# A change to a kernel

A Trainium2 kernel in raw Bass. Each change is traced through the code before it is run; then its result is given, and at the end why.

## The inputs

From the reference program:

~~~python
D_MODEL = 2048
BATCH = 1
SEQ = 256
DEPTH = 2
N_A_LAYERS = DEPTH // 2
N_B_LAYERS = DEPTH - N_A_LAYERS
S5_WIDTH = D_MODEL
S5_GROUP = 16
S5_GROUPS = S5_WIDTH // S5_GROUP
S5_STATE = 64
DT_MIN = 1e-3
DT_MAX = 1e-1
FOX_HEAD_DIM = 128
FOX_HEADS = D_MODEL // FOX_HEAD_DIM
FOX_WIDTH = FOX_HEADS * FOX_HEAD_DIM
Q_BLOCK = 128
RMS_EPS = 1e-6
NEG_INF = -1e30
F32 = jnp.float32
CHUNK = 64
EPS = 1e-6
NEG_INF_2 = -1e30
ROPE_BASE = 10000.0
RET_HEADS = 8
RET_DK = 128
RET_DV = 256
RET_QK_W = RET_HEADS * RET_DK
RET_V_W = RET_HEADS * RET_DV
MLA_HEADS = 16
MLA_Q_RANK = 512
MLA_KV_RANK = 512
MLA_NOPE = 128
MLA_ROPE = 64
MLA_DV = 128
MLA_V_W = MLA_HEADS * MLA_DV
N_BRANCH = 2
IN_SPLITS = (RET_QK_W, RET_QK_W, RET_V_W, RET_V_W, MLA_Q_RANK, MLA_KV_RANK, MLA_ROPE, MLA_V_W, N_BRANCH * D_MODEL)
D_IN = 2 * RET_QK_W + 2 * RET_V_W + MLA_Q_RANK + MLA_KV_RANK + MLA_ROPE + MLA_V_W + N_BRANCH * D_MODEL
_drawn_inputs = setup_inputs
def setup_inputs(seed=0):
    out = dict(first_inputs(seed))
    for name, value in second_inputs(seed + 1).items():
        if name != "x":
            out[name + "_2"] = value
    return out
def setup_inputs(seed=0):
    import zlib
    import numpy as np
    out = dict(_drawn_inputs(seed))
    spreads = {}
    factors = {'s5_a_re': 8.0,
     's5_b_glu': 8.0,
     'kv_norm': 3.648,
     'b_mod_2': 8.0,
     'g_norm_2': 8.0,
     'g_cq_2': 8.0,
     'g_ckv_2': 8.0,
     'w_uq_2': 5.787,
     'g_final_2': 2.82}
    for name, (base, spread) in spreads.items():
        noise = np.random.default_rng([zlib.crc32(name.encode()), seed]).standard_normal(out[name].shape)
        drawn = base * np.exp(spread * noise) if base else spread * noise
        out[name] = __import__('jax').numpy.asarray(drawn.astype(out[name].dtype))
    for name, factor in factors.items():
        out[name] = (out[name] * factor).astype(out[name].dtype)
    return out
~~~

## The kernel

This version passes the check below. Parts that the changes do not touch are left out, as marked.

~~~python
from contextlib import ExitStack
import math
import numpy as np
import concourse.bass as bass
from concourse import mybir
F32 = mybir.dt.float32
F32R = mybir.dt.float32r
I32 = mybir.dt.int32
ALU = mybir.AluOpType
ACT = mybir.ActivationFunctionType
AXX = mybir.AxisListType.X
P = 128
T = 256
D = 2048
KT = D // P
EPS = 1e-6
NEG = -1e30
GC, NS = 16, 64
PAIRS = D // GC // 2
CH = 4
NCH = T // CH
SG = 4
# ... lines 23 to 57 left out
for _l in range(2):
    VEC_AT[f"b_mod{_l}"] = KT * len(VECS) + 48 * _l
    VEC_AT[f"g_cq{_l}"] = KT * len(VECS) + 96 + 8 * _l
    VEC_AT[f"g_ckv{_l}"] = KT * len(VECS) + 96 + 8 * _l + 4
NVEC = KT * len(VECS) + 112
MAGIC = 1.5 * 2.0 ** 23
PI = float(np.float32(3.1415925))
TWO_PI_1 = 6.28125
# ... lines 66 to 72 stand in the diff
         [(f"{n}{l}", g) for l in range(2) for n, g in
          (("pre_l", 4), ("cq", 1), ("ckv", 1), ("mlagated", 4), ("retgated", 4), ("merged", 4))]
def running(pairs):
# ... lines 76 to 82 left out
SPLIT_BEFORE = running(SPLITS)
# ... lines 84 to 88 left out
def hybrid_program(nc, x_t, x_p, wstream, modstream, vecs, s5_adt, s5_b, s5_c, s5_cbd, s5_skip, fox_bf, positions,
                   eye, rope_inv, rope_swap, masks, decay, out):
    K = 1024
    BASE, TOP = 16512, 229344
    with ExitStack() as ctx:
        used = [BASE]
        def at(name, shape, dt, off):
            assert off + 4 * int(np.prod(shape[1:])) <= TOP, (name, off)
            return nc.alloc_sbuf_tensor_at(name, shape, dt, offset=off)
        def take(nbytes):
            o = used[0]
# ... lines 100 to 110 stand in the diff
        whi = [at(f"whi{i}", [P, BW], F32R, o_hi + i * 8 * K) for i in range(SPL)]
        wlo = [at(f"wlo{i}", [P, BW], F32R, o_lo + i * 8 * K) for i in range(SPL)]
        modw = [at(f"modw{i}", [P, MODW], F32, o_mod + i * 4 * K) for i in range(2)]
        modacc = at("modacc", [P, MODW], F32, o_macc)
        w1, w2, w3 = (at(f"w{i + 1}", [P, KT, T], F32, o_w[i]) for i in range(3))
        stg = at("stg", [P, 2, 4, T], F32, o_stg)
        ident = at("ident", [P, P], F32, take(512))
        part = at("part", [P, P], F32, take(512))
        ones_1 = at("ones_1", [P, 1], F32, take(32))
# ... lines 120 to 126 stand in the diff
        gsc = at("gsc", [P, KT], F32, take(64))
# ... lines 128 to 134 stand in the diff
        sm = [at(f"sm{i}", [P, PAIRS], F32, o_w[2] + K + i * 256) for i in range(12)]
        s5c = at("s5c", [P, 16, PAIRS], F32, o_trig)
        s5braw = [at(f"s5braw{i}", [P, 2, PAIRS // SG, GC], F32, o_w[2] + 12 * K + i * 2 * K) for i in range(2)]
        cbd = at("cbd", [P, 2, PAIRS // SG, 2 * GC], F32, o_w[2] + 28 * K)
# ... lines 139 to 155 stand in the diff
        smx = at("smx", [P, 2, 384], F32, o_stg)
        ptx = at("ptx", [P, 2, 384], F32, o_stg + 3 * K)
        vtx = at("vtx", [P, 2, T], F32, o_stg + 6 * K)
        rvt = at("rvt", [P, 2, 2, T], F32, o_stg + 3 * K)
        cqr = at("cqr", [P, 4, T], F32, o_cr)
        ckr = at("ckr", [P, 4, T], F32, o_cr + 4 * K)
        cqs = at("cqs", [P, 4, 2, T], F32R, o_h)
        cks = at("cks", [P, 4, 2, T], F32R, o_h + 8 * K)
        qkv_b = at("qkv_b", [P, 12, T], F32, o_cr)
        stg_tiles = at("stg_tiles", [P, 8, T], F32, o_stg)
        zsig = at("zsig", [P, 4, T], F32, o_cr + 6 * K)
        angs = [at(f"angs{i}", [P, T], F32, o_stg + i * K) for i in range(4)]
# ... lines 168 to 174 stand in the diff
            if name not in sems:
                sems[name] = ctx.enter_context(nc.semaphore(name))
            return sems[name]
# ... lines 178 to 196 left out
        def group(buf):
            return lambda g: buf[:, 4 * g:4 * g + 4, :]
        def vcol(name):
            return lambda i: vec[:, VEC_AT[name] + i:VEC_AT[name] + i + 1]
        def stg_half(g):
            return stg[:, g % 2, :, :]
# ... lines 203 to 208 left out
            def link(ins):
                n[0] += 1
                ins.then_inc(s, 1)
                eng.wait_ge(s, n[0])
# ... lines 213 to 241 left out
        def pieces(key, j):
# ... lines 243 to 245 left out
            first, last = key[1][:2] == "uq" and j == 0, key[1][:3] == "ukv" and j == nb - 1
# ... lines 247 to 251 left out
        def by_pair(first, ps, each):
            ap = s5c[:, first:first + 2, ps] if each else s5c[:, first:first + 1, ps]
            n = ps.stop - ps.start
            return ap.rearrange("p r (m c) -> p r m c", c=1).to_broadcast([P, 2, n, GC])
        def twice(ap):
# ... lines 257 to 264 stand in the diff
        def _(sp):
            sp.dma_start(adt[:, :, :], s5_adt).then_inc(sem("adt_loaded"), 16)
            for g in range(4):
                sp.dma_start(h[:, 4 * g:4 * g + 4, :], x_p[:, 4 * g:4 * g + 4, :]).then_inc(x_loaded[g], 16)
            for dst, src in ((vec[:, :], vecs), (ident[:, :], eye), (swaps[:, :, :], rope_swap), (invf[:, :], rope_inv),
                             (bfv[:, :], fox_bf)):
                sp.dma_start(dst, src).then_inc(params_loaded, 16)
            for n in range(2):
                sp.dma_start(raw[n][:, :], wstream[n]).then_inc(raw_loaded[n], 16)
            sp.dma_start(skipd[:, :, :], s5_skip).then_inc(sem("skip_loaded"), 16)
# ... lines 275 to 289 left out
            sp.dma_start(out, w1[:, :, :]).then_inc(sem("result_stored"), 16)
            sp.wait_ge(sem("result_stored"), 16)
        @block.gpsimd
# ... lines 293 to 299 stand in the diff
                if g + 1 < SG:
                    pool.wait_ge(sem("s5_w0"), g)
                    pool.dma_start(s5braw[(g + 1) % 2][:, :, :, :], s5_b[:, :, group_pairs(g + 1), :]
                                   ).then_inc(sem(f"b_again{g - 1}"), 16)
                pool.wait_ge(sem("k_done"), 4 * g)
# ... lines 305 to 311 stand in the diff
                pool.dma_start(modw[s][:, :], src).then_inc(mod_loaded[s], 16)
            for c in range(len(MOD_JOBS)):
                if c == 0:
# ... lines 315 to 321 left out
        def _(act):
            link = linked(act, "act_step")
            def split_hi(n, s):
                slot = s % RAW
                act.wait_ge(raw_loaded[slot], n * 4 + (16 - 4 * slot))
                act.activation(whi[s % SPL][:, :], raw[slot][:, :], ACT.Copy).then_inc(w_hi_done, 1)
# ... lines 328 to 333 left out
            def project(key, side=None):
                b0 = JOBS[key][0]
                def one(j, s):
                    piece, whole = pieces(key, j)
                    for t, par, _, q in tiles_of(key, j, s):
# ... lines 339 to 344 left out
                        if positive(j, t - 1):
                            act.wait_ge(acc_summed, t - 1)
                        act.activation(acctmp[:, par % 2, :], acc[par % 2][:, T:2 * T], ACT.Copy).then_inc(acc_low_copied, 1)
# ... lines 348 to 354 left out
                    act.wait_ge(sem("v_ready"), CH)
# ... lines 356 to 371 left out
            def split_x(name, src, dst, tiles):
                if tiles:
                    act.wait_ge(acc_done, tiles)
                for g in range(SPLIT_GROUPS[name]):
                    if name in STAGED_BEFORE:
                        act.wait_ge(x_staged, STAGED_BEFORE[name] + g + 1)
                    act.activation(dst[:, 4 * g:4 * g + 4, 0, :], src(g), ACT.Copy).then_inc(x_hi_done, 1)
# ... lines 379 to 382 left out
            def attend_slot(a0, k, heads):
                if k + 1 < heads:
                    i, a = k + 1, a0 + k + 1
                    act.wait_ge(sem("att_max"), a + 1)
                    for n, (lo, hi) in enumerate(((0, 128), (128, 384))):
                        last = act.activation(smx[:, i % 2, lo:hi], smx[:, i % 2, lo:hi], ACT.Exp,
                                              bias=stat[:, i % 2, 2 + n:3 + n], accum_out=stat[:, i % 2, 4 + n:5 + n])
                    last.then_inc(sem("att_exp"), 1)
                if 0 <= k - 1 < heads:
# ... lines 392 to 396 left out
                    act.activation(vtx[:, i % 2, :], bank[3][:, 0:256], ACT.Copy).then_inc(sem("att_copied"), 1)
# ... lines 398 to 404 left out
            for g in range(4):
                act.wait_ge(x_loaded[g], 16)
                act.activation(group(w1)(g), group(h)(g), ACT.Square).then_inc(sem("pre0_square"), 1)
            act.wait_ge(params_loaded, 80)
            act.wait_ge(sem("pre0_square"), 4)
            for k in range(KT):
                last = act.activation(h[:, k, :], h[:, k, :], ACT.Copy, scale=vcol("norm_pre0")(k))
                if k % 4 == 3:
                    last.then_inc(sem("x_scaled"), 1)
            root("pre0")
            split_hi(0, 0)
            split_x("pre0", stg_half, xs, 0)
# ... lines 417 to 425 stand in the diff
                    act.wait_ge(sem("y_done"), 2 * g + b + 1)
                    k = 4 * g + 2 * b
                    act.activation(w1[:, k:k + 2, :], bank[4 + b][:, :].rearrange("p (a t) -> p a t", a=2), ACT.Copy
                                   ).then_inc(sem("y_copied"), 1)
            def take_b(g, i):
                d, r = divmod(i, 2)
                act.wait_ge(sem("b_turned"), 8 * g + i + 1)
                src = bank[4 + i % 2][:, :].rearrange("p (k n) -> p k n", k=4)
                for m in range(2):
                    last = act.activation(bt[:, d, r, :, 64 * m:64 * m + 64], src[:, :, 64 * m:64 * m + 64], ACT.Copy,
                                          scale=half_mask(m))
                last.then_inc(sem("bt_ready"), 1)
            def take_k(g):
                act.wait_ge(sem("k_done"), 4 * (g + 1))
                src = bank[2][:, :].rearrange("p (d k c) -> p d k c", d=CH, k=4)
                for m in range(2):
                    c = slice(GC * m, GC * m + GC)
                    last = act.activation(kc[:, g, :, :, c], src[:, :, :, c], ACT.Copy, scale=half_mask(m))
                last.then_inc(sem("k_copied"), 1)
            def spread_k(g):
# ... lines 446 to 448 left out
                else:
                    act.wait_ge(sem("k_copied"), SG)
                for j in range(4):
                    rows = slice(32 * j, 32 * j + 32)
                    last = act.activation(k128[rows, :, :, rows], kc[rows, g, :, :, :], ACT.Copy)
                last.then_inc(sem("k_spread"), 1)
            def keep_states(b):
# ... lines 456 to 462 stand in the diff
                if i == 0 and g:
                    take_e(g - 1)
# ... lines 465 to 469 left out
            def z_side(j):
                if j == 0:
                    take_e(SG - 1)
                if 1 <= j <= SG:
# ... lines 474 to 520 stand in the diff
                for i in range(4 * g, 4 * g + 4):
                    last = act.activation(w3[:, i, :], w3[:, i, :], ACT.Sigmoid, bias=vcol("b_glu")(i))
                last.then_inc(sem("glu_gate"), 1)
            def glu_side(j):
                if j < 4:
                    if j >= 2:
                        act.wait_ge(sem("z_used"), j - 1)
                    act.activation(stg_half(j), group(w2)(j), ACT.Sigmoid).then_inc(sem("z_gate"), 1)
# ... lines 529 to 535 left out
            for g in range(4):
# ... lines 537 to 539 left out
                act.activation(stg_half(g), group(h)(g), ACT.Square).then_inc(sq_done, 1)
# ... lines 541 to 543 left out
            act.wait_ge(x_lo_done, SPLIT_BEFORE["kv"] + 4)
# ... lines 545 to 554 left out
            def forget(j):
                if j == 0:
                    act.wait_ge(sem("forget_in"), 1)
                    link(act.activation(fcum[0:FOX_H, 1, :], fcum[0:FOX_H, 0, :], ACT.Abs))
                    act.activation(fcum[0:FOX_H, 1, :], fcum[0:FOX_H, 1, :], ACT.Exp, scale=-1.0).then_inc(sem("forget_exp"), 1)
# ... lines 560 to 691 left out
        def _(dve):
# ... lines 693 to 750 left out
            def split_x(name, src, dst, g):
                dve.wait_ge(x_hi_done, SPLIT_BEFORE[name] + g + 1)
                dve.tensor_tensor(out=dst[:, 4 * g:4 * g + 4, 1, :], in0=src(g), in1=dst[:, 4 * g:4 * g + 4, 0, :].bitcast(F32),
                                  op=ALU.subtract).then_inc(x_lo_done, 1)
# ... lines 755 to 794 left out
            def tt(out_, a, b, op):
                return dve.tensor_tensor(out=out_, in0=a, in1=b, op=op)
# ... lines 797 to 861 left out
            for g in range(5):
                if g < 4:
                    dve.wait_ge(sem("x_scaled"), g + 1)
                    if g >= 2:
                        dve.wait_ge(x_lo_done, SPLIT_BEFORE["pre0"] + g - 1)
                    tt(stg_half(g), group(h)(g), bcast(rstd[:, :], 4), ALU.mult).then_inc(x_staged, 1)
# ... lines 868 to 873 left out
            def first_power(g):
# ... lines 875 to 879 left out
                else:
                    dve.wait_ge(x_lo_done, SPLIT_BEFORE["pre0"] + 4)
# ... lines 882 to 884 left out
            def next_power(g, d):
                ps = group_pairs(g)
                if d == 1 and g:
                    dve.wait_ge(sem("k_done"), 4 * g)
# ... lines 889 to 896 left out
            def carry_constants():
# ... lines 898 to 904 left out
                link(tt(S[5], S[0], S[2], ALU.mult))
                tt(C[7], S[3], S[4], ALU.subtract)
# ... lines 907 to 925 stand in the diff
                if j == 8:
                    output_power(1)
                if i == 1:
                    next_power(g, 2)
                if i == 2:
                    next_power(g, 3)
                    if g + 1 < SG:
                        first_power(g + 1)
# ... lines 934 to 959 stand in the diff
                tt(hcross, cross, prev[:, ::-1, :], ALU.mult).then_inc(scanned, 1)
# ... lines 961 to 1023 stand in the diff
                tt(group(w1)(g), group(w1)(g), group(w3)(g), ALU.mult).then_inc(x_staged, 1)
            def glu_side(j):
# ... lines 1026 to 1033 stand in the diff
                    glu_mul(j // 4 - 1)
            project((None, "glu"), lambda j: tile(w3, j), side=glu_side)
            glu_mul(3)
# ... lines 1037 to 1039 left out
            project((None, "s5out"), lambda j: tile(w3, j).rearrange("p (c s) -> p s c", s=CH),
                    turn=lambda ap: ap.rearrange("p (s c) -> p s c", s=CH))
# ... lines 1042 to 1062 left out
            def forget(j):
                if j == 0:
                    dve.tensor_scalar(F[0], krope[0:FOX_H, :], bfv[:, :], None, ALU.add).then_inc(sem("forget_in"), 1)
                    dve.wait_ge(sem("forget_exp"), 1)
                    dve.tensor_scalar(F[1], F[1], 1.0, None, ALU.add).then_inc(sem("forget_1p"), 1)
# ... lines 1068 to 1234 left out
        def _(pe):
# ... lines 1236 to 1328 left out
            def kernels(g, d):
# ... lines 1330 to 1336 left out
                for k in range(4):
                    for r in range(2):
                        for j in range(4):
                            at_k = (4 * d + k) * 2 * GC
                            mm = pe.matmul(bank[2][32 * j:32 * j + 32, at_k:at_k + 2 * GC],
                                           wgen[d % 2][:, r, 4 * k + j, :, :].rearrange("q a c -> q (a c)"),
                                           cbd[:, r, 4 * k + j, :], start=(r == 0), stop=(r == 1 and d > 0),
                                           skip_group_check=True)
                            if k == 3 and r == 1 and 0 < d:
                                mm.then_inc(sem("k_done") if d == CH - 1 else sem("k_half"), 1)
                    if d == 0:
                        for j in range(4):
                            mm = pe.matmul(bank[2][32 * j:32 * j + 32, at_k:at_k + 2 * GC], ident[:, 32 * j:32 * j + 32],
# ... lines 1350 to 1352 left out
            def ends(g):
                pe.wait_ge(acc_summed, 4 * g + 4)
                pe.wait_ge(sem("bt_ready"), 8 * (g + 1))
                pe.wait_ge(sem("k_copied"), g + 1)
                for k in range(4):
                    for r in range(2):
                        at_k = (2 * k + r) * NCH
                        for s in range(CH):
                            for j in range(4):
                                rows = slice(32 * j, 32 * j + 32)
                                mm = pe.matmul(bank[j][:, at_k:at_k + NCH], bt[rows, CH - 1 - s, r, k, :],
                                               w1[rows, 4 * g + k, s * NCH:(s + 1) * NCH], start=(s == 0), stop=(s == CH - 1))
                                if k == 3 and r == 1 and s == CH - 1:
                                    mm.then_inc(sem("e_done"), 1)
            def within(g):
                pe.wait_ge(sem("k_spread"), g + 1)
                pe.wait_ge(sem("y_copied"), 2 * g)
                for k in range(4):
                    at_k = k % 2 * T
                    for d in range(CH):
                        mm = pe.matmul(bank[4 + k // 2][:, at_k + NCH * d:at_k + T], k128[:, d, k, :], w1[:, 4 * g + k, 0:T - NCH * d],
                                       start=(d == 0), stop=(d == CH - 1), skip_group_check=True)
                    if k % 2:
                        mm.then_inc(sem("y_done"), 1)
            def u_side(j):
# ... lines 1378 to 1380 left out
                if j == 0:
                    pe.wait_ge(params_loaded, 80)
# ... lines 1383 to 1389 left out
            def z_side(j):
                if j == 0:
                    ends(SG - 1)
# ... lines 1393 to 1428 stand in the diff
            pe.wait_ge(ms_ready, NORM_NO["post0"] + 1)
            rms("mid", stg_half)
            project((None, "k"), xs, fresh="kv")
# ... lines 1432 to 1436 left out
            def fox_scores(i, b):
                sel = ident[:, i:i + 1]
                for n, (lo, m) in enumerate(((0, P), (P, T))):
# ... lines 1440 to 1442 left out
                    mm = pe.matmul(o, sel.to_broadcast([P, P]), fcum[:, 4, 0:m], start=False, stop=True)
# ... lines 1444 to 1453 left out
            for l in range(2):
# ... lines 1455 to 1459 left out
                def rope_side(j):
                    if j % 2:
                        u = j // 2
                        if u == 0:
                            pe.wait_ge(acc_summed, JOBS[(l, "rv")][1])
# ... lines 1465 to 1468 left out
                def ret_score(i):
# ... lines 1470 to 1477 left out
                    for m in range(2):
                        for e in range(2):
                            mm = pe.transpose(bank[2 + i % 2][:, m * T + e * P:m * T + (e + 1) * P],
# ... lines 1481 to 1507 left out
                def norm_side(j):
# ... lines 1509 to 1517 left out
                    for a in range(2):
                        for e in range(2):
                            mm = pe.matmul(b[:, a * T:(a + 1) * T], part[:, :], src[:, 2 * a + e, :],
# ... lines 1521 to 1526 left out
                def mg_side(j):
                    if j == 1:
                        rms(f"ckv{l}", lambda g: stg_half(0))
                    if j == 2:
                        pe.wait_ge(acc_summed, JOBS[(l, "mg")][1])
# ... lines 1532 to 1534 left out
                def mla_scores(i, b):
                    g, m = divmod(i, HG)
                    if m == 0:
                        pe.wait_ge(acc_summed, JOBS[(l, f"ukv{g}")][1] + 8)
                        pe.wait_ge(rope_done, ROPE_L * l + 11 + 2 * g)
                    half = slice(64 * (m % 2), 64 * (m % 2) + 64)
                    for n, (lo, w) in enumerate(((0, P), (P, T))):
                        o = b[:, lo:lo + w]
                        pe.matmul(o, head_tile(g, m)[:, n * P:(n + 1) * P], head_tile(g, 6 + m)[:, 0:w], start=True, stop=False)
                        mm = pe.matmul(o, head_tile(g, 4 + m // 2)[half, n * P:(n + 1) * P], krope[half, 0:w], start=False, stop=True)
                    return mm
                mla_slot = lambda k: attend_slot(a0, k, MLA_H, mla_scores, lambda i: head_tile(i // HG, 10 + i % HG))
                for g in range(MLA_G):
                    project((l, f"uq{g}"), cqs, fresh=f"cq{l}" if g == 0 else None, kts=4)
                    def q_rope(j):
                        if j == 0:
                            pe.wait_ge(acc_summed, JOBS[(l, f"uq{g}")][1] + 6)
# ... lines 1552 to 1564 left out
                sum_tile(nxt, KT - 1)
        engines.close()
_INS = ["x_t", "x_p", "wstream", "modstream", "vecs", "s5_adt", "s5_b", "s5_c", "s5_cbd", "s5_skip", "fox_bf", "positions",
# ... lines 1568 to 1577 stand in the diff
        inv[:, j] = f[p % (dim // 2)]
    out["rope_inv"] = inv
    swap = np.zeros((P, 2, P), np.float32)
    for j, dim in enumerate((128, 64)):
# ... lines 1582 to 1612 left out
def lay_out(x, norm_pre, norm_post, s5_w_in, s5_a_re, s5_a_im, s5_log_dt, s5_b_re, s5_b_im, s5_c_re, s5_c_im, s5_d,
# ... lines 1614 to 1619 left out
    parts = {"norm_pre0": norm_pre[0], "norm_pre1": norm_pre[1], "norm_post0": norm_post[0], "norm_post1": norm_post[1],
# ... lines 1621 to 1676 left out
~~~

## The check

Each version is built for the chip and then run in the instruction-level simulator with its race detector on. The run must end, and the outputs must be finite and agree with the reference within bounds. A version can fail by a data race, a semaphore race, a deadlock, NaN or inf, wrong values, a read of memory that it has not written, or a refusal by the build. The simulator fills memory that was never written with NaN and refuses most reads of bytes that still belong to an earlier tile.

## Change 1, to the kernel above

~~~diff
--- before.py
+++ after.py
@@ -66,7 +66,6 @@
 TWO_PI_2 = float(np.float32(2 * math.pi - TWO_PI_1).view(np.uint32) & np.uint32(0xFFFFF000)) and \
     float((np.float32(2 * math.pi - TWO_PI_1).view(np.uint32) & np.uint32(0xFFFFF000)).view(np.float32))
 TWO_PI_3 = float(np.float32(2 * math.pi - TWO_PI_1 - TWO_PI_2))
-GELU_IN, GELU_CUBE = math.sqrt(2 / math.pi), 0.044715
 NORMS = [("pre0", 1, D), ("post0", KT, D), ("mid", 4, D), ("post1", KT, D), ("pre_l0", 4, D), ("cq0", 1, 512), ("ckv0", 1, 512),
          ("pre_l1", KT, D), ("cq1", 1, 512), ("ckv1", 1, 512), ("final", KT, D)]
 SPLITS = [("pre0", 4), ("gelu", 4), ("s5gated", 4), ("kv", 4), ("pre1", 4), ("foxgated", 4)] + \
@@ -100,11 +99,11 @@
             used[0] += -(-nbytes // 32) * 32
             assert used[0] <= TOP, used[0]
             return o
-        o_h, o_xs = take(16 * K), take(32 * K)
+        o_h, o_mod, o_stg, o_macc = take(16 * K), take(8 * K), take(8 * K), take(4 * K)
+        o_tmp, o_xs = take(2 * K), take(32 * K)
         o_raw, o_hi, o_lo = take(RAW * 8 * K), take(SPL * 8 * K), take(SPL * 8 * K)
-        o_mod, o_macc = take(2 * 4 * K), take(4 * K)
         o_w = [take(16 * K) for _ in range(3)]
-        o_cr, o_stg = take(16 * K), take(8 * K)
+        o_cr = take(16 * K)
         h = at("h", [P, KT, T], F32, o_h)
         xs = at("xs", [P, KT, 2, T], F32R, o_xs)
         raw = [at(f"raw{i}", [P, BW], F32, o_raw + i * 8 * K) for i in range(RAW)]
@@ -120,7 +119,7 @@
         swaps = at("swaps", [P, 2, P], F32, take(1024))
         o_trig = take(4 * K)
         trig = at("trig", [P, 2, 2, T], F32, o_trig)
-        acctmp = at("acctmp", [P, 2, T], F32, take(2 * K))
+        acctmp = at("acctmp", [P, 2, T], F32, o_tmp)
         vec = at("vec", [P, NVEC], F32, take(4 * NVEC))
         modv = [at(f"modv{l}", [P, 48], F32, take(192)) for l in range(2)]
         cact = at("cact", [P, KT], F32, take(64))
@@ -128,7 +127,7 @@
         rstd = at("rstd", [P, T], F32, take(K))
         o_krope = take(K)
         krope = at("krope", [P, T], F32, o_krope)
-        invf = at("invf", [P, 4], F32, take(32))
+        invf = at("invf", [P, 6], F32, take(32))
         bfv = at("bfv", [FOX_H, 1], F32, take(32))
         stat = at("stat", [P, 2, 8], F32, take(64))
         adt = at("adt", [P, 3, PAIRS], F32, o_w[2])
@@ -139,17 +138,19 @@
         bt = at("bt", [P, CH, 2, 4, P], F32, o_w[1])
         wgen = [at(f"wgen{i}", [P, 2, PAIRS // SG, 2, GC], F32, o_stg + 4 * K * i) for i in range(2)]
         kc = at("kc", [P, SG, CH, 4, 2 * GC], F32, o_mod)
-        wtmp = at("wtmp", [P, 2, PAIRS // SG, GC], F32, o_mod + 8 * K)
-        skipd = at("skipd", [P, KT, 2 * GC], F32, o_mod + 10 * K)
+        wtmp = at("wtmp", [P, 2, PAIRS // SG, GC], F32, o_macc)
+        skipd = at("skipd", [P, KT, 2 * GC], F32, o_macc + 2 * K)
         k128 = at("k128", [P, CH, 4, P], F32, o_w[1] + 8 * K)
         state = at("state", [P, 2, PAIRS, NCH], F32, o_w[2])
-        ring = at("ring", [P, 8, 2, PAIRS], F32, o_mod + 8 * K)
+        ring = at("ring", [P, 12, 2, PAIRS], F32, o_macc)
         craw = at("craw", [P, 2, PAIRS, GC], F32, o_h + 8 * K)
-        vgen = [at(f"vgen{i}", [P, 2, PAIRS, GC], F32, o) for i, o in enumerate((o_h, o_h + 8 * K, o_mod, o_stg))]
+        vall = at("vall", [P, CH, 2, PAIRS, GC], F32, o_h)
+        step_in_slot = (0, 1, 3, 2)
+        vgen = [vall[:, step_in_slot[i], :, :, :] for i in range(CH)]
         vtmp = [at(f"vtmp{i}", [P, PAIRS, GC], F32, o) for i, o in
-                enumerate((o_w[2] + 4 * K, o_w[2] + 8 * K, o_w[1] + 12 * K, o_w[1] + 12 * K))]
-        vedge = at("vedge", [P, CH, 2, 2 * GC], F32, o_krope)
-        gtmp = [at(f"gtmp{i}", [P, 4, T], F32, o) for i, o in enumerate((o_mod + 8 * K, o_trig))]
+                enumerate((o_w[2] + 4 * K, o_w[2] + 8 * K, o_w[2] + 12 * K, o_w[1] + 12 * K))]
+        shift = at("shift", [P, NCH], F32, o_krope)
+        ycs = [at(f"ycs{g}", [P, 4, CH, 4, 2, GC], F32, o_xs + (16 if g == 1 else 24) * K) for g in range(SG)]
         mask = at("mask", [P, 2, 384], F32, o_cr + 12 * K)
         dmat = at("dmat", [P, RET_H, 384], F32, o_cr)
         fcum = at("fcum", [P, 5, T], F32, o_cr)
@@ -168,7 +169,7 @@
         posi = at("posi", [P, T], I32, o_stg + 7 * K)
         acc = [ctx.enter_context(nc.psum_tensor(f"acc{i}", [P, 512], F32)) for i in range(2)]
         bank = [ctx.enter_context(nc.psum_tensor(f"bank{i}", [P, 512], F32)) for i in range(6)]
-        ybank = [[[bank[0], bank[1]], [bank[2], bank[3]]], [[bank[4], bank[5]], acc]]
+        ybank = [[bank[0], bank[1]], [bank[2], bank[3]]]
         away = {n: nc.dram_tensor(n, (P, KT, T), F32, kind="Internal").ap() for n in ("gated_retention", "ga_gate", "residual")}
         sems = {}
         def sem(name):
@@ -257,8 +258,14 @@
             return ap.rearrange("p r m (a c) -> p r m a c", a=1).to_broadcast([P, 2, PAIRS // SG, 2, GC])
         def half_mask(h, rows=slice(0, P)):
             return invf[rows, 2 + h:3 + h]
-        def later(ap):
-            return ap.rearrange("p (k c) -> p k c", c=NCH)[:, :, 1:NCH]
+        def row_mask(m):
+            return invf[:, 4 + m:5 + m]
+        scanned_by = (4, 12, 20, 28, 36, 37, 38, 39, 42, 45, 48, 51, 54, 57, 60, 62)
+        def steps_of(j):
+            return range(scanned_by[j - 1] + 1 if j else 1, scanned_by[j] + 1)
+        def kept_in(j):
+            kept = [0 if i <= 0 else scanned_by[i - 1] // 4 for i in (j - 1, j)]
+            return range(kept[0], kept[1])
         engines = ctx.enter_context(ExitStack())
         block = engines.enter_context(nc.Block())
         @block.sync
@@ -293,7 +300,6 @@
         def _(pool):
             pool.memset(part[:, :], 1.0 / 256).then_inc(sem("ones_set"), 1)
             pool.memset(ones_1[:, :], 1.0).then_inc(sem("ones_set"), 1)
-            pool.memset(vedge[:, :, :, :], 0.0).then_inc(sem("edge_zeroed"), 1)
             pool.wait_ge(x_lo_done, SPLIT_BEFORE["pre0"] + 4)
             pool.dma_start(craw[:, :, :, :], s5_c).then_inc(sem("c_loaded"), 16)
             for g in range(1, SG):
@@ -305,7 +311,7 @@
                 pool.dma_start(cbd[:, :, :, :], s5_cbd[g]).then_inc(sem("cbd_again"), 16)
             pool.wait_ge(sem("e_done"), 4 * SG)
             pool.memset(k128[:, :, :, :], 0.0).then_inc(sem("k_zeroed"), 1)
-            pool.wait_ge(sem("yi_done"), 8 * SG)
+            pool.wait_ge(sem("yc_done"), 2 * SG)
             pool.dma_start(h[:, :, :], x_t).then_inc(sem("x_back"), 16)
             def load(m, s):
                 src = modstream[m] if isinstance(m, int) else modstream[bass.ds(m, 1), :, :].rearrange("a p n -> (a p) n")
@@ -417,9 +423,11 @@
             split_hi(1, 1)
             def take_e(g):
                 act.wait_ge(sem("e_done"), 4 * (g + 1))
+                if g == SG - 1:
+                    act.wait_ge(sem("v_ready"), 3)
                 for j in range(4):
-                    act.activation(state[:, :, :, :].rearrange("p r (q k j) c -> p q j k r c", q=SG, j=4)[:, g, j, :, :, :],
-                                   bank[j][:, :].rearrange("p (k r c) -> p k r c", k=4, r=2), ACT.Copy
+                    act.activation(state[:, :, :, 0:NCH - 1].rearrange("p r (q k j) c -> p q j k r c", q=SG, j=4)[:, g, j, :, :, :],
+                                   bank[j][:, :].rearrange("p (k r c) -> p k r c", k=4, r=2)[:, :, :, 0:NCH - 1], ACT.Copy
                                    ).then_inc(sem("e_copied"), 1)
             def take_y(g):
                 for b in range(2):
@@ -456,7 +464,7 @@
                 n = min(4, NCH - 2 - 4 * b)
                 act.wait_ge(sem("s5_scanned"), 4 * (4 * b + n))
                 act.activation(state[:, :, :, 4 * b + 1:4 * b + 1 + n],
-                               ring[:, 4 * (b % 2):4 * (b % 2) + n, :, :].rearrange("p n r m -> p r m n"), ACT.Copy
+                               ring[:, 4 * (b % 3):4 * (b % 3) + n, :, :].rearrange("p n r m -> p r m n"), ACT.Copy
                                ).then_inc(sem("states_kept"), 1)
             def u_side(j):
                 g, i = divmod(j, 4)
@@ -474,47 +482,44 @@
                     take_y(j - 1)
                 if j < SG:
                     spread_k(j)
-                if j:
-                    keep_states(j - 1)
+                for b in kept_in(j):
+                    keep_states(b)
                 if j == 8:
                     act.activation(cact[:, :], vec[:, VEC_AT["c"]:VEC_AT["c"] + KT], ACT.Sigmoid).then_inc(sem("c_sigmoid"), 1)
-                if j == 13:
-                    act.wait_ge(sem("edge_zeroed"), 1)
-                    for v in range(CH):
-                        act.activation(vedge[:, v, 0, GC:2 * GC], vgen[v][:, 0, 0, :], ACT.Copy)
-                        last = act.activation(vedge[:, v, 1, 0:GC], vgen[v][:, 1, PAIRS - 1, :], ACT.Copy)
-                    last.then_inc(sem("edges_ready"), 1)
                 if j == 14:
                     act.wait_ge(sem("ones_set"), 2)
-                    act.activation(stat[:, 0, 0:1], ones_1[:, :], ACT.Tanh)
+                    act.activation(stat[:, 0, 0:1], ones_1[:, :], ACT.Gelu_apprx_tanh)
             project((None, "z"), side=z_side)
             keep_states(15)
-            def gelu_square(g):
-                act.wait_ge(sem("y_full"), g + 1)
+            def take_yc(g):
+                act.wait_ge(sem("yc_done"), 2 * (g + 1))
                 if g >= 2:
-                    act.wait_ge(sem("gelu_done"), g - 1)
-                act.activation(gtmp[g % 2][:, :, :], group(w1)(g), ACT.Square, scale=math.sqrt(GELU_CUBE)
-                               ).then_inc(sem("gelu_squared"), 1)
-            def gelu_tanh(g):
-                act.wait_ge(sem("gelu_arg"), g + 1)
-                act.activation(gtmp[g % 2][:, :, :], gtmp[g % 2][:, :, :], ACT.Tanh, scale=GELU_IN).then_inc(sem("gelu_tanh"), 1)
+                    act.wait_ge(sem("y_turned"), 4 * g - 6)
+                for b in range(2):
+                    last = act.activation(
+                        ycs[g][:, 2 * b:2 * b + 2, :, :, 0, :].rearrange("p t s j c -> p (t s j) c"),
+                        ybank[g % 2][b][:, :].rearrange("p (n c) -> p n c", c=GC), ACT.Copy, scale=row_mask(0))
+                last.then_inc(sem("yc_even"), 1)
+            def gelu(g):
+                act.wait_ge(sem("y_added"), 2 * (g + 1))
+                act.activation(group(w1)(g), group(w1)(g), ACT.Gelu_apprx_tanh).then_inc(sem("gelu_done"), 1)
             def gelu_hi(g):
                 act.wait_ge(sem("gelu_done"), g + 1)
-                act.activation(xs[:, 4 * g:4 * g + 4, 0, :], group(w1)(g), ACT.Copy, scale=0.5).then_inc(x_hi_done, 1)
+                act.activation(xs[:, 4 * g:4 * g + 4, 0, :], group(w1)(g), ACT.Copy).then_inc(x_hi_done, 1)
             act.wait_ge(acc_done, 32)
-            gelu_square(0)
-            gelu_square(1)
-            gelu_tanh(0)
-            gelu_square(2)
-            gelu_tanh(1)
+            take_yc(0)
+            take_yc(1)
+            gelu(0)
+            take_yc(2)
             gelu_hi(0)
-            gelu_square(3)
-            gelu_tanh(2)
+            gelu(1)
+            take_yc(3)
             gelu_hi(1)
-            gelu_tanh(3)
+            gelu(2)
             gelu_hi(2)
+            gelu(3)
             gelu_hi(3)
-            act.wait_ge(sem("yi_done"), 8 * SG)
+            act.wait_ge(sem("yc_done"), 2 * SG)
             act.dma_start(mask[:, :, :], masks).then_inc(sem("masks_loaded"), 16)
             def glu_gate(g):
                 act.wait_ge(acc_summed, JOBS[(None, "glu")][1] + 4 * g + 4)
@@ -907,19 +912,31 @@
                 link(dve.tensor_scalar(C[8], S[5], 2.0, None, ALU.mult))
                 link(dve.tensor_scalar(C[9], C[8], -1.0, None, ALU.mult))
             every = slice(0, PAIRS)
-            def output_power(v):
+            def output_power(v, parts=range(3)):
                 src, out_, tmp = (vgen[v - 1] if v else craw), vgen[v], vtmp[v][:, :, :]
                 turn = by_pair(5, every, True)[:, 0, :, :]
-                tt(out_[:, :, :, :], src[:, :, :, :], by_pair(4, every, False), ALU.mult)
-                link(tt(tmp, src[:, 1, :, :], turn, ALU.mult))
-                link(tt(out_[:, 0, :, :], out_[:, 0, :, :], tmp, ALU.subtract))
-                link(tt(tmp, src[:, 0, :, :], turn, ALU.mult))
-                tt(out_[:, 1, :, :], out_[:, 1, :, :], tmp, ALU.add).then_inc(sem("v_ready"), 1)
-                dve.wait_ge(sem("v_ready"), v + 1)
+                for part in parts:
+                    if part == 0:
+                        tt(out_[:, :, :, :], src[:, :, :, :], by_pair(4, every, False), ALU.mult).then_inc(sem("v_scaled"), 1)
+                    if part == 1:
+                        link(tt(tmp, src[:, 1, :, :], turn, ALU.mult))
+                        dve.wait_ge(sem("v_scaled"), v + 1)
+                        link(tt(out_[:, 0, :, :], out_[:, 0, :, :], tmp, ALU.subtract))
+                    if part == 2:
+                        link(tt(tmp, src[:, 0, :, :], turn, ALU.mult))
+                        tt(out_[:, 1, :, :], out_[:, 1, :, :], tmp, ALU.add).then_inc(sem("v_ready"), 1)
+                        dve.wait_ge(sem("v_ready"), v + 1)
             def u_side(j):
                 g, i = divmod(j, 4)
                 if j == 0:
                     carry_constants()
+                    dve.wait_ge(params_loaded, 80)
+                    dve.memset(shift[:, 0:1], 0.0).then_inc(sem("shift_set"), 1)
+                    tt(shift[:, 1:NCH], ident[:, 0:NCH - 1], ident[:, NCH:2 * NCH - 1], ALU.add).then_inc(sem("shift_set"), 1)
+                if j == 15:
+                    dve.wait_ge(sem("k_done"), 4 * SG)
+                    output_power(2)
+                    dve.memset(state[:, :, :, NCH - 1:NCH], 0.0).then_inc(sem("state_end_zeroed"), 1)
                 if j == 4:
                     dve.wait_ge(sem("c_loaded"), 16)
                     output_power(0)
@@ -934,26 +951,13 @@
                 if i == 3 and g + 1 < SG:
                     next_power(g + 1, 1)
             project((None, "u"), lambda j: tile(w1, j), side=u_side)
-            same, cross = s5c[:, 8:10, :], s5c[:, 10:12, :]
-            hsame, hcross = s5c[:, 12:14, :], s5c[:, 14:16, :]
-            scanned = sem("s5_scanned")
-            def scan_step(c):
-                prev, now, n0 = state[:, c - 1, :, :], state[:, c, :, :], 4 * (c - 1)
-                if n0:
-                    dve.wait_ge(scanned, n0)
-                tt(hsame, same, prev, ALU.mult).then_inc(scanned, 1)
-                tt(hcross, cross, prev[:, ::-1, :], ALU.mult).then_inc(scanned, 1)
-                dve.wait_ge(scanned, n0 + 1)
-                tt(hsame, hsame, now, ALU.add).then_inc(scanned, 1)
-                dve.wait_ge(scanned, n0 + 3)
-                tt(now, hsame, hcross, ALU.add).then_inc(scanned, 1)
             same = s5c[:, 7:8, :].to_broadcast([P, 2, PAIRS])
             cross = s5c[:, 8:10, :]
             hsame, hcross = s5c[:, 10:12, :], s5c[:, 12:14, :]
             scanned = sem("s5_scanned")
             def scan_step(c):
                 n0 = 4 * (c - 1)
-                prev = ring[:, (c - 2) % 8, :, :] if c > 1 else state[:, :, :, 0]
+                prev = ring[:, (c - 2) % 12, :, :] if c > 1 else state[:, :, :, 0]
                 if n0:
                     dve.wait_ge(scanned, n0)
                 tt(hsame, same, prev, ALU.mult).then_inc(scanned, 1)
@@ -961,63 +965,49 @@
                 dve.wait_ge(scanned, n0 + 1)
                 tt(hsame, hsame, state[:, :, :, c], ALU.add).then_inc(scanned, 1)
                 dve.wait_ge(scanned, n0 + 3)
-                tt(ring[:, (c - 1) % 8, :, :], hsame, hcross, ALU.add).then_inc(scanned, 1)
+                tt(ring[:, (c - 1) % 12, :, :], hsame, hcross, ALU.add).then_inc(scanned, 1)
             def z_side(j):
                 if j == 0:
                     dve.wait_ge(sem("e_copied"), 4 * SG)
-                if j >= 2:
-                    dve.wait_ge(sem("states_kept"), j - 1)
-                for c in range(4 * j + 1, min(4 * j + 5, NCH - 1)):
+                for c in steps_of(j):
+                    if c % 4 == 1 and c > 12:
+                        dve.wait_ge(sem("states_kept"), c // 4 - 2)
                     scan_step(c)
-                if j == 6:
+                if j == 5:
                     dve.wait_ge(sem("k_spread"), SG)
                     dve.wait_ge(sem("y_done"), 2 * SG)
-                    output_power(2)
-                if j == 9:
-                    output_power(3)
+                if j in (5, 6, 7):
+                    output_power(3, (j - 5,))
             project((None, "z"), None, side=z_side)
             dve.wait_ge(sem("c_sigmoid"), 1)
             tt(cact[:, :], cact[:, :], vec[:, VEC_AT["c"]:VEC_AT["c"] + KT], ALU.mult).then_inc(sem("cact_ready"), 1)
+            def take_yc(g):
+                dve.wait_ge(sem("yc_done"), 2 * (g + 1))
+                if g >= 2:
+                    dve.wait_ge(sem("y_turned"), 4 * g - 6)
+                for b in range(2):
+                    last = dve.tensor_scalar(
+                        ycs[g][:, 2 * b:2 * b + 2, :, :, 1, :].rearrange("p t s j c -> p (t s j) c"),
+                        ybank[g % 2][b][:, :].rearrange("p (n c) -> p n c", c=GC), row_mask(1), None, ALU.mult)
+                last.then_inc(sem("yc_odd"), 1)
             def y_add(g):
-                dve.wait_ge(sem("yi_done"), 8 * (g + 1))
                 for b in range(2):
-                    k = 4 * g + 2 * b
-                    y = later(w1[:, k:k + 2, :].rearrange("p a t -> p (a t)"))
-                    for m in range(2):
-                        part_ = later(ybank[g % 2][m][b][:, :])
-                        last = dve.scalar_tensor_tensor(out=y, in0=part_, scalar=half_mask(m), in1=y, op0=ALU.mult, op1=ALU.add)
-                        if m == 0:
-                            link(last)
-                last.then_inc(sem("y_full"), 1)
-            def gelu_arg(g):
-                dve.wait_ge(sem("gelu_squared"), g + 1)
-                dve.scalar_tensor_tensor(out=gtmp[g % 2][:, :, :], in0=gtmp[g % 2][:, :, :], scalar=1.0, in1=group(w1)(g),
-                                         op0=ALU.add, op1=ALU.mult).then_inc(sem("gelu_arg"), 1)
-            def gelu_twice(g):
-                dve.wait_ge(sem("gelu_tanh"), g + 1)
-                dve.scalar_tensor_tensor(out=group(w1)(g), in0=gtmp[g % 2][:, :, :], scalar=1.0, in1=group(w1)(g),
-                                         op0=ALU.add, op1=ALU.mult).then_inc(sem("gelu_done"), 1)
-            def gelu_lo(g):
-                dve.wait_ge(x_hi_done, SPLIT_BEFORE["gelu"] + g + 1)
-                dve.scalar_tensor_tensor(out=xs[:, 4 * g:4 * g + 4, 1, :], in0=group(w1)(g), scalar=0.5,
-                                         in1=xs[:, 4 * g:4 * g + 4, 0, :].bitcast(F32), op0=ALU.mult, op1=ALU.subtract
-                                         ).then_inc(x_lo_done, 1)
+                    dve.wait_ge(sem("y_turned"), 2 * g + b + 1)
+                    y = w1[:, 4 * g + 2 * b:4 * g + 2 * b + 2, :]
+                    tt(y, y, bank[4 + b][:, :].rearrange("p (a t) -> p a t", a=2), ALU.add).then_inc(sem("y_added"), 1)
+            dve.wait_ge(sem("y_copied"), 2 * SG)
+            take_yc(0)
+            take_yc(1)
             y_add(0)
+            take_yc(2)
             y_add(1)
-            gelu_arg(0)
+            split_x("gelu", group(w1), xs, 0)
+            take_yc(3)
             y_add(2)
-            gelu_arg(1)
-            gelu_twice(0)
+            split_x("gelu", group(w1), xs, 1)
             y_add(3)
-            gelu_arg(2)
-            gelu_twice(1)
-            gelu_lo(0)
-            gelu_arg(3)
-            gelu_twice(2)
-            gelu_lo(1)
-            gelu_twice(3)
-            gelu_lo(2)
-            gelu_lo(3)
+            split_x("gelu", group(w1), xs, 2)
+            split_x("gelu", group(w1), xs, 3)
             dve.wait_ge(sem("cact_ready"), 1)
             def glu_mul(g):
                 dve.wait_ge(sem("glu_gate"), g + 1)
@@ -1026,8 +1016,7 @@
                 if j < 4:
                     dve.wait_ge(sem("z_gate"), j + 1)
                     link(tt(stg_half(j), stg_half(j), group(w2)(j), ALU.mult))
-                    dve.scalar_tensor_tensor(out=group(w1)(j), in0=group(w1)(j), scalar=0.5, in1=stg_half(j),
-                                             op0=ALU.mult, op1=ALU.mult).then_inc(sem("z_used"), 1)
+                    tt(group(w1)(j), group(w1)(j), stg_half(j), ALU.mult).then_inc(sem("z_used"), 1)
                 if j == 4:
                     dve.wait_ge(sem("z_used"), 4)
                 if j in (5, 9, 13):
@@ -1393,36 +1382,47 @@
                 if 1 <= j <= SG:
                     within(j - 1)
             project((None, "z"), xs, side=z_side)
-            def spread(s, r, p, m):
-                if (r, p, m) == (0, 0, 1):
-                    return vedge[64:P, s, 0, :]
-                if (r, p, m) == (1, PAIRS - 1, 0):
-                    return vedge[0:64, s, 1, :]
-                at_p = (r * PAIRS + p - m) * GC
-                return vgen[s][64 * m:64 * m + 64, :, :, :].rearrange("q r p c -> q (r p c)")[:, at_p:at_p + 2 * GC]
-            def across(g):
+            def carried(g):
                 if g >= 2:
-                    pe.wait_ge(sem("y_full"), g - 1)
+                    pe.wait_ge(sem("yc_even"), g - 1)
+                    pe.wait_ge(sem("yc_odd"), g - 1)
                 for k in range(4):
-                    for s in range(CH):
-                        at_k = (k % 2 * CH + s) * NCH
+                    dst = ybank[g % 2][k // 2][:, :].rearrange("q (t s j c) -> q t s j c", t=2, s=CH, j=4)[:, k % 2]
+                    for j in range(4):
+                        p = 16 * g + 4 * k + j
                         for r in range(2):
-                            for j in range(4):
-                                for m in range(2):
-                                    rows = slice(64 * m, 64 * m + 64)
-                                    p = 16 * g + 4 * k + j
-                                    mm = pe.matmul(ybank[g % 2][m][k // 2][32 * j:32 * j + 32, at_k + 1:at_k + NCH],
-                                                   spread(s, r, p, m), state[rows, r, p, 0:NCH - 1],
-                                                   start=(r == 0), stop=(r == 1))
-                                    if k == 3 and s == CH - 1 and r == 1:
-                                        mm.then_inc(sem("yi_done"), 1)
-            pe.wait_ge(acc_summed, 32)
+                            for m in range(2):
+                                rows = slice(64 * m, 64 * m + 64)
+                                mm = pe.matmul(dst[rows, :, j, :], state[rows, r, p, :], vall[rows, :, r, p, :],
+                                               start=(r == 0), stop=(r == 1), skip_group_check=True)
+                                if k == 3 and j == 3 and r == 1:
+                                    mm.then_inc(sem("yc_done"), 1)
+            def turn_y(g):
+                pe.wait_ge(sem("yc_even"), g + 1)
+                pe.wait_ge(sem("yc_odd"), g + 1)
+                for b in range(2):
+                    if g:
+                        pe.wait_ge(sem("y_added"), 2 * g + b - 1)
+                    for t in range(2):
+                        for i in range(CH):
+                            at_s = t * T + step_in_slot[i] * NCH
+                            mm = pe.matmul(bank[4 + b][:, at_s:at_s + NCH],
+                                           ycs[g][:, 2 * b + t, i, :, :, :].rearrange("q j m c -> q (j m c)"), shift[:, :],
+                                           start=True, stop=True, skip_group_check=True)
+                    mm.then_inc(sem("y_turned"), 1)
             pe.wait_ge(sem("y_copied"), 2 * SG)
             pe.wait_ge(sem("v_ready"), CH)
-            pe.wait_ge(sem("edges_ready"), 1)
+            pe.wait_ge(sem("shift_set"), 2)
+            pe.wait_ge(sem("state_end_zeroed"), 1)
             pe.wait_ge(sem("states_kept"), 16)
-            for g in range(SG):
-                across(g)
+            carried(0)
+            carried(1)
+            turn_y(0)
+            carried(2)
+            turn_y(1)
+            carried(3)
+            turn_y(2)
+            turn_y(3)
             project((None, "glu"), xs, fresh="gelu")
             project((None, "s5out"), xs, fresh="s5gated", side=sum_side("post0"))
             sum_tile("post0", KT - 1)
@@ -1568,10 +1568,11 @@
         "eye", "rope_inv", "rope_swap", "masks", "decay"]
 def shape_constants():
     out = {"eye": np.eye(P, dtype=np.float32)}
-    inv = np.zeros((P, 4), np.float32)
+    inv = np.zeros((P, 6), np.float32)
     p = np.arange(P)
     for m in range(2):
         inv[:, 2 + m] = p % 32 // 16 == m
+        inv[:, 4 + m] = p // 64 == m
     for j, dim in enumerate((128, 64)):
         ex = (np.arange(0, dim, 2, dtype=np.float32) / np.float32(dim)).astype(np.float32)
         f = (np.float32(1.0) / np.power(np.float32(10000.0), ex, dtype=np.float32)).astype(np.float32)
~~~

### Trace

1. The hunks in order.
- The GELU constants go.
- SBUF order becomes h, mod, stg, macc, tmp, xs, raw and so on. `acctmp` moves to `o_tmp`. `invf` widens to 6 columns.
- `wtmp` and `skipd` sit at `o_macc`. `ring` has 12 slots. `vall` covers 32 KiB from `o_h`. `vtmp[2]` moves to `o_w[2]+12K`. `shift` replaces `vedge`, and `ycs` lies in xs.
- `ybank` uses banks 0 to 3 only.
- Helpers `row_mask`, `scanned_by`, `steps_of` and `kept_in` are new.
- Pool loses a memset and waits on `yc_done`.
- ACT: `take_e` skips column 63, keeps follow a table, and `take_yc` and one Gelu replace the tanh chain.
- DVE: `output_power` is in parts, v=2 moves to u side 15, and `shift`, the zeroed state end, `take_yc` and a new `y_add` appear.
- PE: `carried` and `turn_y` replace `across`.
- The constants gain two mask columns.

2. Space. The same takes are reordered, so the sum stays level. `vall` is 4·2·64·16·4 = 32768 bytes, and h 16K + mod 8K + stg 8K holds exactly that. The slots (0,1,3,2) put v0 at h, v1 at h+8K (over `craw`), v2 in stg and v3 in mod. `invf` needs 24 bytes of its 32. Nothing spills.

3. Is stg free for v2 at u side 15? `wgen` lives there. `dve.wait_ge(sem("k_done"), 4 * SG)` follows the last kernels. A deadlock would need PE to depend on DVE side 15. However, `next_power(g+1, 1)` waits on `k_done` 4(g+1) at side 4g+3 in the same relation (4 at side 3), so 16 at side 15 is the fourth of that series. `vtmp[2]` at w[2]+12K covers both `s5braw` slots, which are dead by then. It also overlaps state pairs 48 to 63, and `if g == SG - 1: act.wait_ge(sem("v_ready"), 3)` holds that writer.

4. v3 goes over `kc`. Side 5 waits for `k_spread` 4 and `y_done` 8, so `kc` and `k128` are finished before part 0 and before `vtmp[3]` is written in part 1. Part 1 waits `v_scaled` ≥ v+1 before it subtracts in place. Parts run at sides 5, 6 and 7 and `v_ready` reaches 4.

5. The scan table. `steps_of` gives 1–4, 5–12, 13–20, 21–28, 29–36, 37, 38, 39, 40–42, and so on up to 61–62. `kept_in` gives block 0 at side 1, blocks 1 and 2 at side 2, 3 and 4 at side 3, 5 and 6 at side 4, 7 and 8 at side 5, block 9 at side 9, and 14 at side 15. Block 15 follows. Step 13 reuses slot 0 and waits `states_kept` 1, step 17 waits 2 (ACT side 2, needing scans from DVE side 1), and step 61 waits 13 (block 12, side 13). Each wait is met by earlier scans, so no cycle appears.

6. The ring's extent is 12·512 = 6144 bytes, so slots 8 to 11 are exactly `acctmp`. Would ACT write `acctmp` during z? The z job gives DVE `None` as destination, and ACT's project contains a wait on `v_ready` CH, which suggests that ACT evacuates z by itself. The deciding lines are left out, so this stays open and is not counted as a finding.

7. The zeroed column: `state[:, :, :, 63]` is written after `k_done` 16, so `cbd` at +28K is dead. `vtmp[2]` is dead too after `v_ready`. ACT writes only columns 0 to 62. PE waits `state_end_zeroed`.

8. `shift`: column c+1 takes ident columns c and 64+c, for c = 0..62. Row 63 and row 127 are zero. `params_loaded` 80 covers ident (five loads of 16), and PE waits `shift_set` 2.

9. `carried`: lhsT is [64 states, 64 chunks], rhs is [64, 4, 16], and the output is 64 partitions from 64m. r=0 starts and r=1 adds with no other start between in those quadrants, since m=1 uses quadrants 2 and 3. Different row tiles share a bank, but the trn2 collision measured in the Trainium skill's PSUM page for two TensorE writes is per bank × quadrant, and here the quadrants differ. Increments per g: two, so 8 in all, matching pool's and ACT's waits.

10. `turn_y`: channel j·32+m·16+c matches `half_mask`'s order. Masked rows 0–63 feed m=0 and rows 64–127 feed m=1, and the shift adds them to column c+1. Slot permutation (0,1,3,2) is its own inverse. Values agree.

11. `ycs`: g=0, 2, 3 share xs+24K and g=1 is at +16K. `take_yc(2)` waits `y_turned` 2 and `take_yc(3)` waits 6, which includes turn 2. `gelu_hi(2)` comes behind `y_added` 6 and `gelu_hi(3)` behind 8. xs reads by z precede `yc_done` on PE, whose matmuls complete in order.

12. Circular waits? PE runs c0, c1, t0, c2, t1, c3, t2, t3. `turn_y(2)` needs `yc_even` 3, `yc_odd` 3 and `y_added` 3 and 4, all issued before ACT and DVE block on `y_turned` 6. There is no cycle.

13. PSUM readers of banks 0 to 3. ACT `take_yc(0)` waits `yc_done` 2, then reads `ybank[0][0]` whole: bank 0, all 128 partitions, with scale `row_mask(0)`. DVE `take_yc(0)` waits `yc_done` 2 and `y_copied` 8, then reads the same bank 0, all 128 partitions, with `row_mask(1)`. Does anything order the two? ACT increments `yc_even` and DVE increments `yc_odd`, and only PE waits on those. `y_copied` 8 comes from ACT long before. For g=1, 2, 3 it is the same: both wait on `yc_done` and `y_turned` alone. So both engines are released by one PE increment and stream 512 elements each from one bank and the same quadrants.

14. Is a read pair harmless? The PSUM page of the Trainium skill says no: ScalarE-read with VectorE-read on one bank × quadrant raises `PSUM_COLLISION`, and the readers mostly get wrong data. The written SBUF bytes are disjoint, which does not help. Overlap is likely, because both engines idle at that wait and both take b=0 first.

15. GELU scaling: the 0.5 factor leaves `gelu_hi`, the low split and `glu_side` together, so they are consistent.

16. Weighing. Addresses, counts and arithmetic close. The open items are the ring over `acctmp`, undecidable here, and the unordered ACT and DVE reads of banks 0 to 3 in `take_yc`, which printed lines establish. A detector that counts only pairs with a write would let that through, and this is the main doubt. The forecast is a PSUM bank conflict at the first `take_yc`.

Verdict before the run: it fails with a data race (chance of passing: 47 in 100).

### Result

The version failed with a data race.

~~~text
PsumBankConflict: PSUM bank conflict (core 0): Activation READ(bank0) and the earlier DVE READ(bank0) both use PSUM bank 2, partitions 0-31, and nothing orders them: the earlier instruction is DVE instruction #431 and engine Activation is only synchronized with DVE instructions through #429.
Prior Instruction I-5276 : DVE TensorScalarPtr wait:S[yc_done]>=2 out=[dt.float32@ycs0_115_set+16:[[2048, 128], [32, 32], [1, 16]]] in=[dt.float32@bank0_set:[[512, 128], [1, 512]], dt.float32@invf_79_set+5:[[6, 128], [1, 1]]] op0=AluOpType.mult reverse0=False op1=AluOpType.bypass reverse1=False apply_transpose=False is_tensor_scalar_addr=False is_scalar_tensor_tensor=False is_tensor_tensor_scan=False negate_second_output=False 
Current Instruction I-974 : ACT Activation wait:S[yc_done]>=2 out=[dt.float32@ycs0_115_set:[[2048, 128], [32, 32], [1, 16]]] in=[dt.float32@bank0_set:[[512, 128], [1, 512]], 0, dt.float32@invf_79_set+4:[[6, 128], [1, 1]], 0] func=ActivationFunctionType.Copy 
~~~

## Trying a fix

Step 13 found it: DVE #431 and the ACT Activation are the two `take_yc(0)` reads of `bank0` (PSUM bank 2), both released by `yc_done` >= 2. One engine must wait for the other; making DVE wait on `yc_even` covers banks 0 to 3 and every g.

~~~diff
--- before.py
+++ after.py
@@ -984,4 +984,5 @@
             def take_yc(g):
                 dve.wait_ge(sem("yc_done"), 2 * (g + 1))
+                dve.wait_ge(sem("yc_even"), g + 1)
                 if g >= 2:
                     dve.wait_ge(sem("y_turned"), 4 * g - 6)
~~~

`yc_even` g+1 rises after both ACT reads of group g, so DVE reads follow them; PE already waits for both counts before rewriting the banks. No cycle appears: ACT `take_yc(2)` needs only `y_add(0)`, and `take_yc(3)` only `y_add(1)`, both earlier in DVE order. No space or count changes. The remaining risk is a later fault in lines left out, such as the modulation loads, or in the values, which the failed run never reached. Chance of passing: 85 in 100.

The patched version passed the check.

The pass confirms the missing order. The patch cures the fault, though the patched version was not run on a chip. The forecast's "`take_yc(3)` only `y_add(1)`" is false: its `y_turned` >= 6 needs `turn_y(2)`, which waits for `yc_odd` >= 3 from DVE's `take_yc(2)`; still no cycle. Given up is the overlap within a group, more than needed: with a count per b, DVE could read the first bank while ACT reads the second.

## Why change 1 failed

The PSUM page of the Trainium skill gives the rule: two engines on one bank and quadrant must be ordered, reads against reads included. Before the change only DVE read these results, in `y_add` under both masks, so no second reader existed.

A run on a chip would go wrong whenever the reads overlap: `PSUM_COLLISION`, and mostly wrong data. This kernel was not run on a chip.

The trace in hindsight. The forecast of the trace was right, and steps 13 and 14 decided it. One clause of step 13 is false: for g=1, 2, 3 "both wait on `yc_done` and `y_turned` alone". The code has `if g >= 2`, so g = 1 waits for `yc_done` >= 4 with no `y_turned` wait; the finding stands.

The run settles the doubt in step 16: the detector counts a pair of reads too. Step 6 rested on left-out lines: the 6144-byte ring does cover `acctmp` in slots 8 to 11. The patch leaves that overlap alone, and the simulator did not object to it in the patched version.

To carry over. When a change splits the evacuation of a PSUM result between ScalarE and VectorE, check which bank and quadrants each engine reads, not only which bytes it writes. Reads of one bank and quadrant by two engines need an order, or separate banks or quadrants, whichever semaphores release them.
